# A change to a kernel

A Trainium2 kernel in raw Bass. Each change is traced through the code before it is run; then its result is given, and at the end why.

## The inputs

From the reference program:

~~~python
D_MODEL = 1024
BATCH = 1
SEQ = 512
DEPTH = 1
D_MIX = D_MODEL
D_A = D_MIX // 2
D_B = D_MIX - D_A
HEAD_A = 64
G_A = D_A // HEAD_A
HEAD_B = 64
H_B = D_B // HEAD_B
CHUNK = 128
DECAY_RANK = 64
ICLR_RANK = 64
LN_EPS = 1e-5
GN_EPS = 64e-5
ALPHA = (2 * DEPTH) ** 0.25
BETA = (8 * DEPTH) ** -0.25
N_COLS_A = 3 * D_A
N_COLS_B = 4 * D_B + DECAY_RANK + ICLR_RANK
N_COLS = N_COLS_A + N_COLS_B
DEPTH_2 = 2
N_MIXERS = 2
N_MLA = (DEPTH_2 + 1) // 2
N_HGRN = DEPTH_2 // 2
MLA_HEADS = 8
MLA_Q_LORA = 512
MLA_KV_LORA = 256
MLA_NOPE = 128
MLA_ROPE = 64
MLA_V = 128
ROPE_BASE = 10000.0
ATTN_BLOCK = 128
HGRN_HEADS = 8
HGRN_DK = D_MODEL // HGRN_HEADS
HGRN_DV = D_MODEL // HGRN_HEADS
HGRN_CHUNK = 32
D_FF = 4 * D_MODEL
EPS = 1e-6
_drawn_inputs = setup_inputs
def setup_inputs(seed=0):
    out = dict(first_inputs(seed))
    for name, value in second_inputs(seed + 1).items():
        if name != "x":
            out[name + "_2"] = value
    return out
def setup_inputs(seed=0):
    import zlib
    import numpy as np
    out = dict(_drawn_inputs(seed))
    spreads = {}
    factors = {'ln_v_g': 7.281,
     'ln_v_b': 28.845,
     'gn_g': 4.516,
     'gn_b': 3.895,
     'hgrn_lb_logits_2': 8.0,
     'b_spatial': 3.641}
    for name, (base, spread) in spreads.items():
        noise = np.random.default_rng([zlib.crc32(name.encode()), seed]).standard_normal(out[name].shape)
        drawn = base * np.exp(spread * noise) if base else spread * noise
        out[name] = __import__('jax').numpy.asarray(drawn.astype(out[name].dtype))
    for name, factor in factors.items():
        out[name] = (out[name] * factor).astype(out[name].dtype)
    return out
~~~

## The kernel

This version passes the check below. Parts that the changes do not touch are left out, as marked.

~~~python
from contextlib import ExitStack
import numpy as np
import concourse.bass as bass
from concourse import mybir
F32 = mybir.dt.float32
F32R = mybir.dt.float32r
I32 = mybir.dt.int32
ALU = mybir.AluOpType
ACT = mybir.ActivationFunctionType
AX = mybir.AxisListType.X
P = 128
def block_kernel(nc, x, c, w_ada, b_ada, w_in, mu_b, ln_v_g, ln_v_b, w_spatial, b_spatial, w0, w_up, a0, a_up,
# ... lines 13 to 15 left out
    T, D = x.shape[1], x.shape[2]
    KT = D // P
    TT = T // P
    DA = D // 2
    JA = DA // P
    HB = 64
    NH = DA // HB
# ... lines 23 to 36 left out
    with ctx:
        base = -(-nc.sbuf_base // 32) * 32
        ctx.enter_context(nc.sbuf_tensor("arena", [P, 206 * 256], F32))
        placed = {}
        def at(name, kb, shape, dt=F32):
            placed[name] = nc.alloc_sbuf_tensor_at(name, shape, dt, offset=base + int(kb * 1024))
            return placed[name]
        def sem(name):
            return ctx.enter_context(nc.semaphore(name))
# ... lines 46 to 49 left out
        AH = at("act_high", 40, [P, KT, T], F32R)
        AL = at("act_low", 56, [P, KT, T], F32R)
# ... lines 52 to 54 left out
        TMP = [at(f"tmp{n}", 120 + 2 * n, [P, T]) for n in range(6)]
# ... lines 56 to 60 left out
        BONES = at("head_ones", 139, [P, P])
        COL = at("cols", 139.5, [P, 192])
        MOD = at("mod", 140.25, [P, 24])
        SMALL = at("small", 140.375, [P, 96])
        CST = at("consts", 140.75, [P, 8])
# ... lines 66 to 70 left out
        VC = at("v_centred", 181, [P, TT * NH, HB])
        VFM = at("v_feature", 181, [P, JA, T])
        VSQ = at("v_sq", 191, [P, TT * NH, HB])
        U = at("u_act", 141, [P, JA, T])
        SG = at("gate_a", 149, [P, JA, T])
        WSP = at("w_spatial_sb", 157, [P, NH, P])
        WSPT = at("w_spatial_t", 161, [P, NH, P])
        LVG = at("ln_v_gain", 165, [P, DA])
        LVB = at("ln_v_bias", 167, [P, DA])
        BSP = at("b_spatial_sb", 169, [P, JA, P])
        WUA = at("w_up_a_up", 171, [P, DA])
        RKVG = at("rkvg", 72, [P, 4 * JA, T])
        WAD = at("wd_ad", 104, [P, T])
        PR = at("p_shift", 106, [P, 2, T + 2])
        CS = at("decay_sum", 149, [P, JA, T])
        SIG = at("decay_sig", 157, [P, JA, T])
        ICL = at("iclr_a", 173, [P, JA, T])
        KKN = at("kk_norm", 181, [P, JA, T])
        SQB = at("sq_bulk", 40, [P, JA, T])
# ... lines 90 to 102 left out
        S = at("state", 113.25, [P, JA, CH])
        FS = at("state_decay", 114.25, [P, 3, JA])
        MSKSD = at("mask_sd", 114.5, [P, CH])
        SEL = at("head_select", 201, [P, JA, NH])
        SELT = at("head_spread", 201.5, [NH, JA, P])
        HST = at("head_stats", 203.5, [NH, T])
# ... lines 109 to 169 left out
        WHZ = at("w_high_z", 153, [P, 8, P], F32R)
        WLZ = at("w_low_z", 157, [P, 8, P], F32R)
        LBS = at("hg_bounds", 204.5, [P, 3 * HEADS])
# ... lines 173 to 178 stand in the diff
        DEVC = at("dev_cols", 140.5, [P, TT])
        RSTDC = at("rstd_cols", 140.53125, [P, TT])
        PREC = at("pre_cols", 140.5625, [P, TT])
        PRES = at("pre_scales", 140.59375, [P, TT])
        PB = [ctx.enter_context(nc.psum_tensor(f"bank{n}", [P, 512], F32)) for n in range(8)]
# ... lines 184 to 207 left out
        def col(name, j=0, n=1, p0=0, p1=P):
            return COL[p0:p1, col_of[name] + j:col_of[name] + j + n]
# ... lines 210 to 212 left out
        B0 = A0 + 3 * JA
        O0 = B0 + 4 * JA + 1
# ... lines 215 to 242 left out
        bc_loaded = sem("bc_loaded")
# ... lines 244 to 246 left out
        w_hi, w_lo = sem("w_hi"), sem("w_lo")
        job_done = sem("job_done")
# ... lines 249 to 254 left out
        free = {n: sem("free_" + n) for n in ("a", "b", "o", "mi", "h", "mo", "f0", "g", "go", "f1")}
        v_turned = sem("v_turned")
        v_gelu, v_ms, v_sd, v_ready = sem("v_gelu"), sem("v_ms"), sem("v_sd"), sem("v_ready")
        wsp_t, wsp_r, sp_done, u_ready, oa_ready = (sem("wsp_t"), sem("wsp_r"), sem("sp_done"), sem("u_ready"),
                                                    sem("oa_ready"))
        wsp_masked = sem("wsp_masked")
# ... lines 261 to 267 stand in the diff
        ch_exp, ch_vs, ch_ops, ch_g, ch_t, ch_nd, ch_tok = (sem("ch_" + n) for n in ("exp", "vs", "ops", "g", "t",
                                                                                     "nd", "tok"))
        pw_pe, pw_dve, pw_act, in_pe, in_dve, in_act = (sem(n) for n in ("pw_pe", "pw_dve", "pw_act", "in_pe",
                                                                         "in_dve", "in_act"))
        mv_done, mv_read = sem("mv_done"), sem("mv_read")
        z_done, z_read, u_done, u_read, s_new, y_done, y_read = (
            sem("z_done"), sem("z_read"), sem("u_done"), sem("u_read"), sem("s_new"), sem("y_done"), sem("y_read"))
# ... lines 275 to 305 left out
        def add_tile_squares(engine, use):
            for k in range(1, KT):
                engine.wait_ge(pre_sq, use * KT + k + 1)
                engine.tensor_tensor(SQA[:, :], (M[:, 0, :] if k == 1 else SQA[:, :]), M[:, k, :], ALU.add)
# ... lines 310 to 315 stand in the diff
            step(0, 0, None, None, None, None)
            step(1, 1, 0, 0, None, None)
            with engine.Fori(0, (NCH - 2) // 3) as g:
# ... lines 319 to 322 left out
        w_in_v = w_in.rearrange("(k p) n -> p k n", p=P)
# ... lines 324 to 334 left out
        def _(sp):
            sp.dma_start(CSIL[:, 0:KT], c.rearrange("a (p j) -> (a p) j", j=KT)).then_inc(c_loaded, 16)
            for n in range(6):
                if n >= 2:
                    sp.wait_ge(ada_part, n - 1)
                if n == 4:
                    for j in range(2):
                        sp.dma_start(WR[:, j, :, :], w_in_v[:, :, j * P:(j + 1) * P]).then_inc(w_loaded[j], 16)
                sp.dma_start(ADA[:, n % 2], ada_v[:, :, n * T:(n + 1) * T]).then_inc(ada_loaded[n % 2], 16)
            def load(c0, src, r=0, kt=8, m=P):
# ... lines 345 to 354 stand in the diff
            for j in range(QL + KVL):
                load(I0 + j, mla_in_v[:, :, j * P:(j + 1) * P])
            load(H0 - 1, mla_in_v[:, :, (QL + KVL) * P:(QL + KVL) * P + ROPE], m=ROPE)
            with sp.Fori(0, HEADS) as h:
                load(H0, uq_v[:, :, bass.ds(h * (NOPE + ROPE), NOPE)], h * 4, kt=QL)
                load(H0 + 1, uq_v[:, :, bass.ds(h * (NOPE + ROPE) + NOPE, ROPE)], h * 4, kt=QL, m=ROPE)
                load(H0 + 2, ukv_v[:, :, bass.ds(h * 2 * P, P)], h * 4, kt=KVL)
                load(H0 + 3, ukv_v[:, :, bass.ds(h * 2 * P + P, P)], h * 4, kt=KVL)
# ... lines 363 to 383 left out
            for h in range(2):
                for a in range(2):
                    sp.wait_ge((out_h, out_r)[a], HALF_T * (h + 1))
                    sp.dma_start(out_v[:, HALF_T * h:HALF_T * (h + 1), a * T:(a + 1) * T],
                                 OTOK[:, HALF_T * h:HALF_T * (h + 1), a * T:(a + 1) * T]).then_inc(stored, 16)
            sp.wait_ge(stored, 64)
        @block.gpsimd
        def _(gp):
# ... lines 392 to 421 left out
            gp.dma_start(WSP[:, :, :], w_spatial.rearrange("g t s -> t g s")).then_inc(bc_loaded, 16)
            gp.dma_start(LVG[:, :], ln_v_g.rearrange("g d -> (g d)").partition_broadcast(P)).then_inc(bc_loaded, 16)
            gp.dma_start(LVB[:, :], ln_v_b.rearrange("g d -> (g d)").partition_broadcast(P)).then_inc(bc_loaded, 16)
            for a in range(2):
                gp.dma_start(BSP[a * HB:(a + 1) * HB, :, :],
                             b_spatial.rearrange("(j a) t -> a j t", a=2)[a].partition_broadcast(HB))\
                    .then_inc(bc_loaded, 16)
            gp.dma_start(WUA[0:64, :], w_up).then_inc(bc_loaded, 16)
            gp.dma_start(WUA[64:128, :], a_up).then_inc(bc_loaded, 16)
            gp.wait_ge(bc_loaded, 16 * 7)
            gp.affine_select(out=WSP[:, :, :], in_=WSP[:, :, :], compare_op=ALU.is_ge, fill=0.0, base=0,
                             pattern=[[0, NH], [-1, P]], channel_multiplier=1).then_inc(wsp_masked, 1)
            def low(c0, r=0, kt=8, m=P):
                gp.wait_ge(w_hi, c0 + 1 + r)
                gp.tensor_tensor(WL[:, c0 % 2, 0:kt, 0:m], WR[:, c0 % 2, 0:kt, 0:m],
                                 WH[:, c0 % 2, 0:kt, 0:m].bitcast(F32), ALU.subtract).then_inc(w_lo, 1)
# ... lines 438 to 455 left out
            def boundary(b, c0):
                for c in range(c0 + KT - 2, c0 + KT + 3):
                    low_x(c, c0)
# ... lines 459 to 468 stand in the diff
            for j in range(JA):
                for a in range(2):
                    gp.memset(SEL[a * HB:(a + 1) * HB, j, 2 * j + a:2 * j + a + 1], 1.0)
                    gp.drain()
            sel_f = SELT[:, :, :].rearrange("h j p -> h (j p)")
            gp.affine_select(out=sel_f, in_=sel_f, compare_op=ALU.is_ge, fill=0.0, base=0,
                             pattern=[[1, JA * P]], channel_multiplier=-HB)
# ... lines 476 to 482 stand in the diff
            gp.drain()
            for half in range(2):
                rows_ = MSKG[half * CH:(half + 1) * CH, :]
                gp.affine_select(out=rows_[:, 0:CH], in_=rows_[:, 0:CH], compare_op=ALU.is_gt, fill=0.0,
                                 base=0, pattern=[[1, CH]], channel_multiplier=-1)
# ... lines 488 to 493 stand in the diff
                                 pattern=[[-1, CH]], channel_multiplier=1)
                md = MSKD[half * CH:(half + 1) * CH, :].rearrange("p (b t) -> p b t", t=16)
                gp.affine_select(out=md, in_=md, compare_op=ALU.is_gt, fill=1.0, base=0,
                                 pattern=[[16, CH // 16], [0, 16]], channel_multiplier=-1)
                gp.drain()
# ... lines 499 to 505 stand in the diff
            gp.memset(CMASK[:, :], 0.0)
            gp.drain()
            gp.affine_select(out=CMASK[:, :], in_=CMASK[:, :], compare_op=ALU.is_ge, fill=NEG, base=0,
                             pattern=[[-1, P]], channel_multiplier=1).then_inc(const_pool, 1)
            for j in range(QL + KVL):
                low(I0 + j)
# ... lines 512 to 559 left out
        def _(pe):
            def job(c0, r, fr, n, kt=8, m=P, hi=AH, lo=AL, k0=0, token_major=False, ready=None):
                s = c0 % 2
                pe.wait_ge(w_lo, c0 + 1 + r)
                pe.wait_ge(fr, n)
                if not token_major:
                    for k in range(kt):
                        if ready is not None:
                            pe.wait_ge(ready[0], ready[1] + k + 1)
                        for w, a in ((WH, hi), (WH, lo), (WL, hi)):
                            mm = pe.matmul(PB[s][0:m, :], w[:, s, k, 0:m], a[:, k0 + k, :],
                                           start=(k == 0 and w is WH and a is hi), stop=(k == kt - 1 and w is WL))
                else:
                    for t in range(TT):
                        for k in range(kt):
                            for w, a in ((WH, hi), (WH, lo), (WL, hi)):
                                mm = pe.matmul(PB[s][:, t * P:(t + 1) * P], a[:, k0 + k, t * P:(t + 1) * P],
                                               w[:, s, k, :], start=(k == 0 and w is WH and a is hi),
                                               stop=(k == kt - 1 and w is WL))
                mm.then_inc(job_done, 1)
# ... lines 580 to 608 left out
            def part(c, bank_credit, use, k0, k1, hi=AH, lo=AL):
# ... lines 610 to 617 left out
                if k1 == KT:
                    mm.then_inc(job_done, 1)
# ... lines 620 to 631 left out
            with pe.Fori(0, JA // 2) as i:
                for s in range(2):
                    job(A0 + 2 * JA + s, i * 2, free["a"], i * 2 + s + 1 + 2 * JA)
# ... lines 635 to 638 left out
                    mm = pe.transpose(PB[4 + j][:, t * P:(t + 1) * P], VFM[:, j, t * P:(t + 1) * P], IDENT[:, :])
                mm.then_inc(v_turned, 1)
            pe.wait_ge(wsp_masked, 1)
# ... lines 642 to 683 stand in the diff
            def hs(h, bank):
                return PB[bank][h % 2 * HB:h % 2 * HB + HB, h // 2 * HB:(h // 2 + 1) * HB]
            def each(bank, left, right):
                for h, j, p in heads():
                    mm = pe.matmul(hs(h, bank), left[p:p + HB, j, :], right[p:p + HB, j, :], start=True, stop=True)
# ... lines 689 to 770 left out
            pe.wait_ge(y_read, NCH + 1)
# ... lines 772 to 778 left out
            pe.wait_ge(hs_rs, 2)
            for j in range(JA):
                pe.matmul(PB[2 + j][:, :], SELT[:, j, :], HST[:, :], start=True, stop=True).then_inc(hs_sp, 1)
            def half_job(c, c0, bank, h, hi, lo, passes, hooks=None, k0=0, k1=KT, first=None, last=None):
                wh, wl = weights(c, c0)
                for k in range(k0, k1):
                    if first is not None:
                        pe.wait_ge(first[0], first[1] + k + 1)
# ... lines 787 to 814 left out
            def tail(b, c0, fr, f0, n_act, hi, lo, ending=False):
# ... lines 816 to 820 left out
                for k in range(WHOLE, KT):
                    if k > WHOLE:
                        pe.wait_ge(fr, f0 + 3 + k - 1)
                    half_job(c0 + k, c0, tail_bank(c0, k, 1), 1, hi, lo, all_passes, last=lo,
                             hooks={2: lambda: token_stat(b, 0, n_act)} if k == WHOLE else None)                        .then_inc(job_done, 1)
                    if k == WHOLE:
                        token_spread(b, 0)
            def head(b, c0, fr, f0, n_act):
# ... lines 829 to 843 left out
                for k in range(KT):
                    for i in range(3):
                        half_job(c1 + i, c0, head_bank(c1, i), 1, AH, AL, hi_passes, k0=k, k1=k + 1,
                                 first=ready(act_hi, 1) if i == 0 else None)
                for i in range(3):
                    half_job(c1 + i, c0, head_bank(c1, i), 1, AH, AL, lo_pass, last=AL,
                             first=ready(act_lo, 1) if i == 0 else None).then_inc(job_done, 1)
            def after_head(c0, fr, f0, hook=None):
# ... lines 852 to 861 left out
                mm.then_inc(job_done, 1)
# ... lines 863 to 1001 left out
            def hgrn(n, o, second=False):
                if second:
# ... lines 1004 to 1008 left out
                    mm.then_inc(job_done, 1)
# ... lines 1010 to 1104 left out
        def _(act):
# ... lines 1106 to 1108 left out
            act.activation(CSIL[:, KT:2 * KT], CSIL[:, 0:KT], ACT.Silu).then_inc(c_ready, 1)
            def high(c0, r=0, kt=8, m=P):
                act.wait_ge(w_loaded[c0 % 2], (c0 // 2 + 1) * 16 + r * 8)
                if c0 >= 2:
                    act.wait_ge(job_done, c0 - 1 + r)
                act.activation(WH[:, c0 % 2, 0:kt, 0:m], WR[:, c0 % 2, 0:kt, 0:m], ACT.Copy).then_inc(w_hi, 1)
            for k in range(KT):
                act.wait_ge(x_turned, k + 1)
                act.activation(XH[:, k, :], PB[k % 6][:, :], ACT.Copy).then_inc(x_read, 1)
# ... lines 1118 to 1122 left out
            for k in range(KT):
                act.activation(AH[:, k, :], XH[:, k, :], ACT.Identity, scale=MOD[:, KT + k:KT + k + 1],
                               bias=MOD[:, k:k + 1]).then_inc(act_hi, 1)
            for i in range(3 * JA):
                if i:
                    high(A0 + i + 1)
                act.wait_ge(job_done, A0 + i + 1)
                if i < JA:
                    act.activation(U[:, i, :], PB[(A0 + i) % 2][:, :], ACT.Gelu_apprx_tanh).then_inc(free["a"], 1)
# ... lines 1132 to 1137 left out
                        act.sem_inc(v_gelu, 1)
                else:
                    act.activation(SG[:, i - 2 * JA, :], PB[(A0 + i) % 2][:, :], ACT.Silu).then_inc(free["a"], 1)
# ... lines 1141 to 1182 stand in the diff
                act.activation(EL[:, :, :], CS[:, :, t0], ACT.Exp, scale=-KAPPA)
                act.activation(ENL[:, :, :], CS[:, :, t0], ACT.Exp, scale=KAPPA)
# ... lines 1185 to 1190 stand in the diff
                                   RKVG[:, 2 * JA:3 * JA, bass.ds(k * CH, CH)], ACT.Copy)
                act.drain()
                act.sem_inc(ch_vs, 1)
            def step(k1, s1, k2, s2, k3, s3):
                if k1 is not None:
                    act.wait_ge(ch_ops, k1 + 1)
                    prepare(following(k1))
# ... lines 1198 to 1206 left out
                    act.activation(X1T[:, :, :].rearrange(flat), PB[2][:, 0:JA * CH], ACT.Copy).then_inc(pw_act, 1)
# ... lines 1208 to 1214 left out
                if k1 is not None:
                    act.wait_ge(mv_done, k1 + 1)
                    act.activation(ZS[s1][:, :, :].rearrange(flat), PB[0][:, 0:JA * CH], ACT.Copy).then_inc(mv_read, 1)
                if k1 is not None:
                    act.wait_ge(pw_pe, k1 * 4 + 2)
                    act.activation(X1T[:, :, :].rearrange(flat), PB[2][:, 0:JA * CH], ACT.Copy).then_inc(pw_act, 1)
                if k2 is not None:
                    act.wait_ge(in_pe, k2 * 4 + 3)
                    act.activation(F2[:, :, :].rearrange(flat), PB[5][:, 0:JA * CH], ACT.Copy).then_inc(in_act, 1)
                if k3 is not None:
                    act.wait_ge(s_new, k3 + 2)
                    act.activation(YT[:, :, bass.ds(k3 * CH, CH)],
                                   PB[7][:, 0:JA * CH].rearrange("p (j t) -> p j t", j=JA), ACT.Copy)\
                        .then_inc(y_read, 1)
# ... lines 1229 to 1237 stand in the diff
            high(O0 + 1)
            act.wait_ge(hs_rs, 2)
            for k in range(KT):
                if k >= JA:
                    act.wait_ge(ob_ready, k - JA + 1)
                src = U[:, k, :] if k < JA else CS[:, k - JA, :]
                act.activation(AH[:, k, :], src, ACT.Copy).then_inc(act_hi, 1)
# ... lines 1245 to 1252 left out
            act.activation(R2[:, :], PB[2][:, :], ACT.Copy, scale=1.0 / D).then_inc(ln_act, 1)
# ... lines 1254 to 1257 left out
            act.activation(R2[:, :], PB[3][:, :], ACT.Sqrt, scale=1.0 / D, bias=CST[:, 0:1]).then_inc(ln_act, 1)
            norms, squares = [0], [0]
            def squares_of(src, n, ready, first):
                for k in range(n):
                    squares[0] += 1
                    if ready is not None:
                        act.wait_ge(ready, first + k)
                    act.wait_ge(nm_sq, squares[0])
                    act.activation(TMP[(squares[0] - 1) % 2][:, :], src[:, k, :], ACT.Square).then_inc(nm_act, 1)
# ... lines 1267 to 1297 left out
            for k in range(QL + KVL):
# ... lines 1299 to 1302 left out
                act.activation(CQH[:, k, :], CQ[:, k, :], ACT.Copy, scale=g).then_inc(cqh_ready, 1)
            def step(n, sn, o, so, last=False):
                def exponentials(q):
                    w = (q + 1) * P
                    act.wait_ge(h_mx, o * TT + q + 1)
                    act.activation(PRB[q][:, 0:w], PB[SBANK[q]][:, 0:w], ACT.Exp, scale=SCALE,
                                   bias=SMALL[:, 8 + q:9 + q], accum_out=SMALL[:, 16 + q:17 + q])
                    act.drain()
                    act.sem_inc(h_exp, 1)
                def turned(q):
                    act.wait_ge(h_pt, o * TT + q + 1)
                    act.activation(PT[:, q % 2, 0:q + 1, :].rearrange("p b s -> p (b s)"),
                                   PB[4 + q % 2][:, 0:(q + 1) * P], ACT.Copy).then_inc(h_ptr, 1)
# ... lines 1316 to 1323 left out
                if n is not None:
                    act.wait_ge(job_done, n * 4 + H0 + 1)
                    act.activation(QN[sn][:, :], PB[H0 % 2][:, :], ACT.Copy).then_inc(h_q, 1)
# ... lines 1327 to 1335 left out
                if n is not None:
                    act.wait_ge(job_done, n * 4 + H0 + 3)
                    act.activation(KN[sn][:, :], PB[H0 % 2][:, :], ACT.Copy).then_inc(h_q, 1)
# ... lines 1339 to 1341 left out
                if n is not None:
                    act.wait_ge(job_done, n * 4 + H0 + 4)
# ... lines 1344 to 1350 left out
            def high_x(c, c0, done=None):
                act.wait_ge(w_loaded[c % 2], (c // 2 + 1) * 16)
                if done is not None:
                    act.wait_ge(job_done, done)
                act.activation(weights(c, c0)[0][:, :, :], WR[:, c % 2, :, :], ACT.Copy).then_inc(w_hi, 1)
            outs = [0]
            def square_out(k, cols, bank=None):
# ... lines 1358 to 1361 left out
                dst = TMP[(squares[0] - 1) % 2] if bank is None else bank
                act.activation(dst[:, cols], M[:, k, cols], ACT.Square).then_inc(nm_act, 1)
            def boundary(b, c0, gains, scaled=False, prefetched=True):
                whole = slice(0, T)
                last = gains is None
                def dev(h):
# ... lines 1368 to 1371 left out
                    else:
                        for t in range(h * HALF_T, (h + 1) * HALF_T):
                            act.activation(DEVC[:, t:t + 1], PB[2][:, t:t + 1], ACT.Sqrt, scale=PRES[:, t:t + 1],
                                           bias=CST[:, 3:4])
# ... lines 1376 to 1422 left out
            def mlp(l, j0):
# ... lines 1424 to 1438 left out
                def hidden(q, i, s, bank=None):
                    act.wait_ge(job_done, j0 + 1 + s + q * 2 * KT + i * 2)
# ... lines 1441 to 1466 left out
            def hgrn(n, o, second=False):
# ... lines 1468 to 1473 left out
                if n is not None:
                    act.wait_ge(free["g"], n * 4 + 3)
                    act.activation(FG[:, :], TG[2][:, :], ACT.Sigmoid).then_inc(g_sig, 1)
# ... lines 1477 to 1483 left out
                    act.activation(QG[:, :], TG[1][:, :], ACT.Silu).then_inc(g_sig, 1)
# ... lines 1485 to 1503 left out
                if o is not None:
# ... lines 1505 to 1507 left out
                    act.activation(OSD[:, :], OSD[:, :], ACT.Exp, scale=-0.5).then_inc(g_sd, 1)
                    act.wait_ge(free["g"], o * 4 + 6)
                    act.activation(GG[:, :], TG[3][:, :], ACT.Silu).then_inc(g_gate, 1)
# ... lines 1511 to 1534 left out
        def _(dve):
            def bc(ap, n):
                return ap.unsqueeze(2).broadcast_to([ap.shape[0], ap.shape[1], n])
            def bc1(ap, n):
                return ap.unsqueeze(1).broadcast_to([ap.shape[0], n, ap.shape[1]])
            def tt(out_, a, b, op):
                return dve.tensor_tensor(out_, a, b, op)
            def stt(out_, a, sc, b, op0, op1):
                return dve.scalar_tensor_tensor(out=out_, in0=a, scalar=sc, in1=b, op0=op0, op1=op1)
            def after(signal, n=1):
                dve.drain()
                dve.sem_inc(signal, n)
            MUL, ADD, SUB = ALU.mult, ALU.add, ALU.subtract
# ... lines 1548 to 1574 left out
            for k in range(KT):
# ... lines 1576 to 1579 left out
                tt(AL[:, k, :], t[:, :], AH[:, k, :].bitcast(F32), SUB).then_inc(act_lo, 1)
            weigh(4)
            weigh(5)
            dve.wait_ge(ada_done, 6)
            tt(MOD[:, 2 * KT:3 * KT], PB[6][:, 2 * KT:3 * KT], col("b_ada", 2 * KT, KT), ADD).then_inc(gate_ready, 1)
# ... lines 1585 to 1590 stand in the diff
                                PB[4 + j][:, :].rearrange("p (t f) -> p t f", t=TT))
            dve.drain()
            dve.tensor_reduce(SMALL[:, 0:32], VTOK[:, :, :], AX, ADD)
# ... lines 1594 to 1679 stand in the diff
                stt(AR[slot][:, :, 0:CH], KKN[:, :, t0], -1.0, EX[:, :, :], MUL, MUL)
                tt(AR[slot][:, :, CH:P], R_[:, :, t0], EL[:, :, :], MUL)
                for p in (0, CH):
                    tt(BK[p:p + CH, :, p:p + CH], ICL[p:p + CH, :, t0], ENL[p:p + CH, :, :], MUL)
                    tt(BK[p:p + CH, :, CH - p:P - p], K_[p:p + CH, :, t0], ENL[p:p + CH, :, :], MUL)
            def copied(dst, bank, signal):
                dve.tensor_copy(dst[:, :, :].rearrange(flat), PB[bank][:, 0:JA * CH]).then_inc(signal, 1)
# ... lines 1687 to 1689 left out
            def step(k1, s1, k2, s2, k3, s3):
# ... lines 1691 to 1694 left out
                if k1 is not None:
# ... lines 1696 to 1702 left out
                    for a in range(2):
                        half = slice(a * CH, (a + 1) * CH)
# ... lines 1705 to 1720 left out
                if k3 is not None:
                    dve.wait_ge(u_done, k3 + 1)
                    for a in range(2):
                        half = slice(a * CH, (a + 1) * CH)
# ... lines 1725 to 1730 left out
                if k1 is not None:
# ... lines 1732 to 1734 left out
                    for a in range(2):
                        half = slice(a * CH, (a + 1) * CH)
# ... lines 1737 to 1747 left out
                if k1 is not None:
                    dve.tensor_copy(FS[:, (s1 + 1) % 3, :], EL[:, :, CH - 1])
                    after(ch_ops)
                if k1 is not None:
                    dve.wait_ge(pw_pe, k1 * 4 + 3)
                    added(TD, 3, TD, pw_dve)
                if k2 is not None:
                    dve.drain()
# ... lines 1756 to 1764 stand in the diff
                stt(YT[:, j, :], PB[2 + j][:, :], -1.0 / HB, YT[:, j, :], MUL, ADD)
            dve.drain()
            tt(SQB[:, :, :], YT[:, :, :], YT[:, :, :], MUL)
            after(gn_dve)
            dve.wait_ge(hs_sd, 2)
            dve.reciprocal(HST[:, :], HST[:, :])
            after(hs_rs)
            def low_out(k):
                src = U[:, k, :] if k < JA else CS[:, k - JA, :]
                dve.wait_ge(act_hi, 8 * USE["out"] + k + 1)
                tt(AL[:, k, :], src, AH[:, k, :].bitcast(F32), SUB).then_inc(act_lo, 1)
# ... lines 1776 to 1778 left out
            for j in range(JA):
                dve.wait_ge(hs_sp, JA + j + 1)
                tt(KKN[:, j, :], YT[:, j, :], PB[2 + j][:, :], MUL)
                dve.drain()
                dve.tensor_scalar(KKN[:, j, :], KKN[:, j, :], col("gn_g", j), col("gn_b", j), MUL, ADD)
                dve.drain()
# ... lines 1785 to 1790 stand in the diff
            low_out(2 * JA - 1)
            for k in range(KT):
                dve.wait_ge(job_done, O0 + k + 1)
                stt(M[:, k, :], PB[(O0 + k) % 2][:, :], MOD[:, 2 * KT + k:2 * KT + k + 1], XH[:, k, :], MUL, ADD)\
# ... lines 1795 to 1802 left out
            for k in range(KT):
                tt(M[:, k, :], M[:, k, :], R2[:, :], SUB).then_inc(ln_sub, 1)
# ... lines 1805 to 1827 left out
            def boundary(b, c0, fr, layer, which, adding=False):
# ... lines 1829 to 1872 left out
                for k in range(WHOLE):
                    dve.wait_ge(job_done, c0 + k + 1)
# ... lines 1875 to 1888 left out
                dve.wait_ge(job_done, c0 + WHOLE + 1)
# ... lines 1890 to 1892 left out
                dve.wait_ge(job_done, c0 + KT - 1)
# ... lines 1894 to 1896 left out
                dve.wait_ge(job_done, c0 + KT)
# ... lines 1898 to 1939 left out
            for k in range(QL + KVL):
# ... lines 1941 to 1950 left out
                dve.wait_ge(job_done, I0 + k + 1)
# ... lines 1952 to 1959 left out
            def latents(k0, n, norm, r):
                for k in range(n + 1):
# ... lines 1962 to 1964 left out
                    if k:
                        dve.wait_ge(cqh_ready, k0 + k)
                        stt(CQL[:, k0 + k - 1, :], CQ[:, k0 + k - 1, :], col(norm, k - 1),
                            CQH[:, k0 + k - 1, :].bitcast(F32), MUL, SUB).then_inc(cq_lo, 1)
            inverse(TMP[3])
            latents(0, QL, "q_norm", TMP[3])
            dve.wait_ge(job_done, H0)
# ... lines 1972 to 1979 left out
            def step(n, sn, o, so, last=False):
                def row_max(q):
# ... lines 1982 to 1988 left out
                    dve.tensor_scalar(SMALL[:, 8 + q:9 + q], SMALL[:, q:q + 1], -SCALE, None, MUL).then_inc(h_mx, 1)
# ... lines 1990 to 2005 left out
                if n is not None:
                    dve.wait_ge(job_done, n * 4 + H0 + 2)
# ... lines 2008 to 2041 left out
            def mlp(l, j0):
# ... lines 2043 to 2045 left out
                def up(q):
                    with dve.Fori(0, KT // 2) as i:
                        for s in range(2):
# ... lines 2049 to 2053 left out
                            tt(HL[:, bass.ds(i * 2 + s, 1), :], TMP[4 + s][:, :].rearrange("p (a t) -> p a t", a=1),
                               HH[:, bass.ds(i * 2 + s, 1), :].bitcast(F32), SUB).then_inc(m_hidlo, 1)
# ... lines 2056 to 2172 left out
def kernel(**inputs):
# ... lines 2174 to 2177 left out
    half = 32
# ... lines 2179 to 2186 left out
~~~

## The check

Each version is built for the chip and then run in the instruction-level simulator with its race detector on. The run must end, and the outputs must be finite and agree with the reference within bounds. A version can fail by a data race, a semaphore race, a deadlock, NaN or inf, wrong values, a read of memory that it has not written, or a refusal by the build. The simulator fills memory that was never written with NaN and refuses most reads of bytes that still belong to an earlier tile.

## Change 1, to the kernel above

~~~diff
--- before.py
+++ after.py
@@ -173,6 +173,7 @@
         LBH = at("hg_bound", 204.75, [P, 2])
         LNSQ = at("ln_squares", 88, [P, KT, T])
         BON = at("bonus", 120, [P, JA, T])
+        SQP = at("sq_prep", 120, [P, JA, T])
         FC = at("inv_freq_sb", 205, [ROPE, 1])
         OTOK = at("out_tok", 88, [P, TT, D])
         DIAG = at("rstd_diag", 134, [P, TT, P])
@@ -261,7 +262,7 @@
         p_copied, p_free = sem("p_copied"), sem("p_free")
         lr_tanh, lr_done, lr_sig = sem("lr_tanh"), sem("lr_done"), sem("lr_sig")
         sel_ready, hs_sd, hs_rs, hs_sp = (sem(n) for n in ("sel_ready", "head_sd", "head_rstd", "head_spread_done"))
-        decay_ready = sem("decay_ready")
+        decay_ready, kn_read = sem("decay_ready"), sem("kn_read")
         kk_sq, kk_ss, rk_ready, rk_done, bulk_ready = (sem("kk_sq"), sem("kk_ss"),
                                                               sem("rk_ready"), sem("rk_done"), sem("bulk_ready"))
         g_silu = sem("g_silu")
@@ -310,6 +311,9 @@
                 engine.drain()
             engine.sem_inc(nm_dve, 1)
         SBANK = (2, 3, 7, 2)
+        DECAY_BANK, RATE_BANK, SPREAD_BANK, BONUS_BANK = (6, 7, 2, 3), (4, 5, 6, 7), (3, 4, 5, 6), (7, 2, 3, 4)
+        LOWR, KEYS, RECV, VALS, GATE = 4 * JA, JA, 0, 2 * JA, 3 * JA
+        MIXES = [LOWR] + [first + j for first in (KEYS, RECV, VALS, GATE) for j in range(JA)]
         def following(k):
             return (k + 1) & (NCH - 1)
         def rwkv_pipeline(engine, step):
@@ -345,10 +349,11 @@
                 if c0 >= 2:
                     sp.wait_ge(w_lo, c0 - 1 + r)
                 sp.dma_start(WR[:, c0 % 2, 0:kt, 0:m], src).then_inc(w_loaded[c0 % 2], 16)
-            with sp.Fori(1, (O0 - 1) // 2) as i:
+            with sp.Fori(1, B0 // 2) as i:
                 for s in range(2):
                     load(A0 + 2 + s, w_in_v[:, :, bass.ds(i * 2 * P + s * P, P)], (i - 1) * 2)
-            load(O0 - 1, w_in_v[:, :, (O0 - 1) * P:O0 * P])
+            for n, m in enumerate(MIXES):
+                load(B0 + n, w_in_v[:, :, (B0 + m) * P:(B0 + m + 1) * P])
             with sp.Fori(0, KT // 2) as i:
                 for s in range(2):
                     load(O0 + s, w_out_v[:, :, bass.ds(i * 2 * P + s * P, P)], i * 2)
@@ -459,10 +464,6 @@
                 low_half(b, 0)
                 low_half(b, 1)
                 low_x(c0 + KT + 3, c0)
-            with gp.Fori(0, O0 // 2) as i:
-                for s in range(2):
-                    low(s, i * 2)
-            low(O0 - 1)
             gp.memset(SEL[:, :, :], 0.0)
             gp.memset(SELT[:, :, :], 1.0)
             gp.drain()
@@ -476,7 +477,14 @@
             gp.drain()
             gp.affine_select(out=sel_f, in_=sel_f, compare_op=ALU.is_gt, fill=0.0, base=HB,
                              pattern=[[-1, JA * P]], channel_multiplier=HB).then_inc(sel_ready, 1)
-            gp.wait_ge(p_free, 2 + 4 * JA + 1)
+            with gp.Fori(0, B0 // 2) as i:
+                for s in range(2):
+                    low(s, i * 2)
+            low(B0)
+            low(B0 + 1)
+            low(B0 + 2)
+            gp.drain()
+            gp.wait_ge(p_free, 2)
             gp.memset(MSKG[:, :], 1.0)
             gp.memset(MSKS[:, :], 1.0)
             gp.memset(MSKD[:, :], 0.0)
@@ -488,6 +496,8 @@
                 gp.affine_select(out=rows_[:, CH:2 * CH], in_=rows_[:, CH:2 * CH], compare_op=ALU.is_ge,
                                  fill=0.0, base=0, pattern=[[1, CH]], channel_multiplier=-1)
                 gp.drain()
+            low(B0 + 3)
+            gp.drain()
             for half in range(2):
                 ms = MSKS[half * CH:(half + 1) * CH, :]
                 gp.affine_select(out=ms, in_=ms, compare_op=ALU.is_gt, fill=0.0, base=0,
@@ -499,7 +509,11 @@
                 gp.affine_select(out=md, in_=md, compare_op=ALU.is_ge, fill=0.0, base=15,
                                  pattern=[[16, CH // 16], [0, 16]], channel_multiplier=-1)
                 gp.drain()
+                low(B0 + 4 + half)
+                gp.drain()
             gp.tensor_tensor(MSKSD[:, :], MSKS[:, :], MSKD[:, :], ALU.mult).then_inc(const_pool, 1)
+            for c in range(B0 + 6, O0):
+                low(c)
             with gp.Fori(0, KT // 2) as i:
                 for s in range(2):
                     low(O0 + s, i * 2)
@@ -642,42 +656,66 @@
             for g in range(NH):
                 mm = pe.transpose(PB[2 + g // 4][:, (g % 4) * P:(g % 4 + 1) * P], WSP[:, g, :], IDENT[:, :])
             mm.then_inc(wsp_t, 1)
-            with pe.Fori(0, 2 * JA) as i:
-                for s in range(2):
-                    job(B0 + s, i * 2, free["b"], i * 2 + s + 1)
-            job(O0 - 1, 0, free["b"], 4 * JA + 1)
-            pe.wait_ge(wsp_r, 1)
-            pe.wait_ge(v_ready, 1)
-            for j in range(JA):
-                for t in range(TT):
-                    for a in range(2):
-                        g = 2 * j + a
-                        mm = pe.matmul(PB[2 + j][a * HB:(a + 1) * HB, t * P:(t + 1) * P],
-                                       VC[:, t * NH + g, :], WSPT[:, g, :], start=True, stop=True)
-                mm.then_inc(sp_done, 1)
-            pe.wait_ge(lr_tanh, 1)
-            for j in range(JA):
-                mm = pe.matmul(PB[(6 + j) % 8][:, :], WUA[0:64, j * P:(j + 1) * P], WAD[0:64, :],
-                               start=True, stop=True)
-                mm.then_inc(lr_done, 1)
-            pe.wait_ge(oa_ready, 1)
-            for j in range(JA):
-                mm = pe.matmul(PB[2 + j][:, :], WUA[64:128, j * P:(j + 1) * P], WAD[64:128, :],
-                               start=True, stop=True)
-                mm.then_inc(lr_done, 1)
-            pe.wait_ge(kk_sq, 1)
-            pe.wait_ge(lr_sig, 2)
-            pe.wait_ge(sel_ready, 1)
-            for j in range(JA):
-                mm = pe.matmul(PB[6][0:NH, :], SEL[:, j, :], SQB[:, j, :], start=(j == 0), stop=(j == JA - 1))
-            mm.then_inc(kk_ss, 1)
-            pe.wait_ge(rk_ready, 1)
-            for j in range(JA):
-                mm = pe.matmul(PB[2 + j][:, :], BONES[:, :], SQB[:, j, :], start=True, stop=True)
-            mm.then_inc(rk_done, 1)
-            pe.wait_ge(hs_rs, 1)
-            for j in range(JA):
-                pe.matmul(PB[(6 + j) % 8][:, :], SELT[:, j, :], HST[:, :], start=True, stop=True).then_inc(hs_sp, 1)
+            def mix_jobs(n0, n1):
+                for n in range(n0, n1):
+                    job(B0 + n, 0, free["b"], n + 1)
+            def spatial():
+                pe.wait_ge(wsp_r, 1)
+                pe.wait_ge(v_ready, 1)
+                for j in range(JA):
+                    for t in range(TT):
+                        for a in range(2):
+                            g = 2 * j + a
+                            mm = pe.matmul(PB[2 + j][a * HB:(a + 1) * HB, t * P:(t + 1) * P],
+                                           VC[:, t * NH + g, :], WSPT[:, g, :], start=True, stop=True)
+                    mm.then_inc(sp_done, 1)
+            def decay_up():
+                pe.wait_ge(lr_tanh, 1)
+                for j in range(JA):
+                    if j >= 2:
+                        pe.wait_ge(oa_ready, j - 1)
+                    pe.matmul(PB[DECAY_BANK[j]][:, :], WUA[0:64, j * P:(j + 1) * P], WAD[0:64, :],
+                              start=True, stop=True).then_inc(lr_done, 1)
+            def rate_up():
+                pe.wait_ge(oa_ready, JA)
+                for j in range(JA):
+                    if j >= 2:
+                        pe.wait_ge(lr_sig, j - 1)
+                    pe.matmul(PB[RATE_BANK[j]][:, :], WUA[64:128, j * P:(j + 1) * P], WAD[64:128, :],
+                              start=True, stop=True).then_inc(lr_done, 1)
+            def key_norm():
+                pe.wait_ge(sel_ready, 1)
+                pe.wait_ge(lr_sig, 3)
+                pe.wait_ge(kk_sq, 1)
+                for j in range(JA):
+                    mm = pe.matmul(PB[2][0:NH, :], SEL[:, j, :], SQP[:, j, :], start=(j == 0), stop=(j == JA - 1))
+                mm.then_inc(kk_ss, 1)
+            def key_spread():
+                pe.wait_ge(lr_sig, 2 * JA - 1)
+                pe.wait_ge(hs_rs, 1)
+                for j in range(JA):
+                    pe.matmul(PB[SPREAD_BANK[j]][:, :], SELT[:, j, :], HST[:, :], start=True, stop=True)\
+                        .then_inc(hs_sp, 1)
+            def bonus_sum():
+                pe.wait_ge(rk_ready, 1)
+                pe.wait_ge(lr_sig, 2 * JA)
+                pe.wait_ge(hs_sd, 1)
+                pe.wait_ge(kn_read, 2)
+                for j in range(JA):
+                    mm = pe.matmul(PB[BONUS_BANK[j]][:, :], BONES[:, :], SQP[:, j, :], start=True, stop=True)
+                mm.then_inc(rk_done, 1)
+            mix_jobs(0, 6)
+            spatial()
+            mix_jobs(6, 8)
+            decay_up()
+            mix_jobs(8, 9)
+            rate_up()
+            key_norm()
+            mix_jobs(9, 12)
+            key_spread()
+            mix_jobs(12, 14)
+            bonus_sum()
+            mix_jobs(14, 4 * JA + 1)
             pe.wait_ge(bulk_ready, 1)
             def heads():
                 return [(h, h // 2, (h % 2) * HB) for h in range(NH)]
@@ -1141,42 +1179,6 @@
             act.drain()
             act.sem_inc(u_ready, 1)
             act.sem_inc(free["b"], 2)
-            def shifted(i, s):
-                high(B0 + 1 + s, i * 2)
-                act.wait_ge(job_done, B0 + 1 + s + i * 2)
-                act.wait_ge(p_free, i * 2 + s + 1)
-                act.activation(PR[:, s, 1:T + 1], PB[(B0 + s) % 2][:, :], ACT.Copy).then_inc(p_copied, 1)
-                act.drain()
-                act.sem_inc(free["b"], 1)
-            shifted(0, 0)
-            act.wait_ge(v_ms, 1)
-            act.activation(SMALL[:, 64:96], SMALL[:, 32:64], ACT.Sqrt, scale=1.0 / HB, bias=CST[:, 0:1])\
-                .then_inc(v_sd, 1)
-            shifted(0, 1)
-            with act.Fori(1, 2 * JA) as i:
-                for s in range(2):
-                    shifted(i, s)
-            high(O0)
-            act.wait_ge(job_done, O0)
-            act.wait_ge(p_free, 4 * JA + 1)
-            act.activation(PR[:, 0, 1:T + 1], PB[(O0 - 1) % 2][:, :], ACT.Copy).then_inc(p_copied, 1)
-            act.wait_ge(p_free, 2 + 4 * JA + 1)
-            act.activation(WAD[0:64, :], WAD[0:64, :], ACT.Tanh).then_inc(lr_tanh, 1)
-            for j in range(JA):
-                act.wait_ge(lr_done, j + 1)
-                act.activation(SIG[:, j, :], PB[(6 + j) % 8][:, :], ACT.Sigmoid, bias=col("w0", j))
-            act.drain()
-            act.sem_inc(lr_sig, 1)
-            for j in range(JA):
-                act.wait_ge(lr_done, JA + j + 1)
-                act.activation(ICL[:, j, :], PB[2 + j][:, :], ACT.Sigmoid, bias=col("a0", j))
-            act.drain()
-            act.sem_inc(lr_sig, 1)
-            act.activation(RKVG[:, 3 * JA:4 * JA, :], RKVG[:, 3 * JA:4 * JA, :], ACT.Silu).then_inc(g_silu, 1)
-            act.wait_ge(kk_ss, 1)
-            act.activation(HST[:, :], PB[6][0:NH, :], ACT.Sqrt, bias=CST[0:NH, 1:2]).then_inc(hs_sd, 1)
-            act.wait_ge(decay_ready, 1)
-            act.sem_inc(y_read, 1)
             flat = "p h s -> p (h s)"
             def prepare(k):
                 t0 = bass.ds(k * CH, CH)
@@ -1185,6 +1187,38 @@
                 act.activation(EX[:, :, :], SIG[:, :, t0], ACT.Exp, scale=-KAPPA)
                 act.drain()
                 act.sem_inc(ch_exp, 1)
+            def shifted(n):
+                high(B0 + n + 1)
+                act.wait_ge(job_done, B0 + n + 1)
+                act.wait_ge(p_free, n + 1)
+                act.activation(PR[:, n % 2, 1:T + 1], PB[(B0 + n) % 2][:, :], ACT.Copy).then_inc(p_copied, 1)
+                act.drain()
+                act.sem_inc(free["b"], 1)
+            for n in range(4 * JA + 1):
+                shifted(n)
+                if n == 1:
+                    act.wait_ge(p_free, 3)
+                    act.activation(WAD[0:64, :], WAD[0:64, :], ACT.Tanh).then_inc(lr_tanh, 1)
+                elif n == 2:
+                    act.wait_ge(v_ms, 1)
+                    act.activation(SMALL[:, 64:96], SMALL[:, 32:64], ACT.Sqrt, scale=1.0 / HB, bias=CST[:, 0:1])\
+                        .then_inc(v_sd, 1)
+                elif n == 7:
+                    for j in range(JA):
+                        act.wait_ge(lr_done, j + 1)
+                        act.activation(SIG[:, j, :], PB[DECAY_BANK[j]][:, :], ACT.Sigmoid, bias=col("w0", j))\
+                            .then_inc(lr_sig, 1)
+                elif n == 8:
+                    for j in range(JA):
+                        act.wait_ge(lr_done, JA + j + 1)
+                        act.activation(ICL[:, j, :], PB[RATE_BANK[j]][:, :], ACT.Sigmoid, bias=col("a0", j))\
+                            .then_inc(lr_sig, 1)
+                    act.wait_ge(kk_ss, 1)
+                    act.activation(HST[:, :], PB[2][0:NH, :], ACT.Sqrt, bias=CST[0:NH, 1:2]).then_inc(hs_sd, 1)
+                elif n == 4 * JA - 2:
+                    act.wait_ge(decay_ready, 1)
+                    prepare(0)
+            act.sem_inc(y_read, 1)
             def values(k):
                 for half in range(2):
                     act.activation(VS[:, :, half * CH:(half + 1) * CH],
@@ -1229,9 +1263,10 @@
                 if k1 is not None:
                     act.wait_ge(pw_pe, k1 * 4 + 3)
                     act.activation(X1T[:, :, :].rearrange(flat), PB[2][:, 0:JA * CH], ACT.Copy).then_inc(pw_act, 1)
-            prepare(0)
             values(0)
             rwkv_pipeline(act, step)
+            act.wait_ge(p_free, 2 + 4 * JA + 1)
+            act.activation(RKVG[:, 3 * JA:4 * JA, :], RKVG[:, 3 * JA:4 * JA, :], ACT.Silu).then_inc(g_silu, 1)
             act.wait_ge(gn_pe, 2)
             act.activation(HST[:, :], PB[6][0:NH, :], ACT.Sqrt, scale=1.0 / HB, bias=CST[0:NH, 2:3])\
                 .then_inc(hs_sd, 1)
@@ -1585,6 +1620,15 @@
             dve.tensor_scalar(XH[:, :, :], XH[:, :, :], ALPHA, None, MUL)
             dve.memset(PR[:, :, 0:1], 0.0)
             after(p_free, 2)
+            def mix(n):
+                s, m = n % 2, MIXES[n]
+                dve.wait_ge(p_copied, n + 1)
+                tt(TMP[4 + s][:, :], PR[:, s, 0:T], PR[:, s, 1:T + 1], SUB)
+                dve.drain()
+                stt(WAD[:, :] if m == LOWR else RKVG[:, m, :], TMP[4 + s][:, :], col("mu", m), PR[:, s, 1:T + 1],
+                    MUL, ADD)
+                dve.drain()
+                dve.sem_inc(p_free, 1)
             for j in range(JA):
                 dve.wait_ge(v_turned, j + 1)
                 dve.tensor_copy(VTOK[:, :, :].rearrange("p (t g) d -> p t (g d)", t=TT)[:, :, j * P:(j + 1) * P],
@@ -1594,86 +1638,87 @@
             dve.drain()
             dve.tensor_scalar(SMALL[:, 0:32], SMALL[:, 0:32], 1.0 / HB, None, MUL)
             dve.drain()
+            mix(0)
             tt(VC[:, :, :], VTOK[:, :, :], bc(SMALL[:, 0:32], HB), SUB)
             dve.drain()
             tt(VSQ[:, :, :], VC[:, :, :], VC[:, :, :], MUL)
             dve.drain()
+            mix(1)
             dve.tensor_reduce(SMALL[:, 32:64], VSQ[:, :, :], AX, ADD).then_inc(v_ms, 1)
-            dve.wait_ge(v_sd, 1)
-            dve.reciprocal(SMALL[:, 64:96], SMALL[:, 64:96])
-            dve.drain()
-            tt(VC[:, :, :], VC[:, :, :], bc(SMALL[:, 64:96], HB), MUL)
-            dve.drain()
-            dve.wait_ge(bc_loaded, 16 * 7)
-            vt = VC[:, :, :].rearrange("p (t g) d -> p t (g d)", t=TT)
-            tt(vt, vt, bc1(LVG[:, :], TT), MUL)
-            dve.drain()
-            tt(vt, vt, bc1(LVB[:, :], TT), ADD).then_inc(v_ready, 1)
             dve.wait_ge(wsp_t, 1)
             for a in range(2):
                 dve.tensor_copy(WSPT[:, 4 * a:4 * a + 4, :].rearrange("p g t -> p (g t)"), PB[2 + a][:, :])
             after(wsp_r)
-            def mix(s, dst, mu):
-                tt(TMP[4 + s][:, :], PR[:, s, 0:T], PR[:, s, 1:T + 1], SUB)
-                dve.drain()
-                stt(dst, TMP[4 + s][:, :], mu, PR[:, s, 1:T + 1], MUL, ADD)
-                dve.drain()
-                dve.sem_inc(p_free, 1)
-            for i in range(4 * JA):
-                dve.wait_ge(p_copied, i + 1)
-                mix(i % 2, RKVG[:, i, :], col("mu", i))
-            dve.wait_ge(p_copied, 4 * JA + 1)
-            mix(0, WAD[:, :], col("mu", 4 * JA))
+            mix(2)
+            dve.wait_ge(v_sd, 1)
+            dve.reciprocal(SMALL[:, 64:96], SMALL[:, 64:96])
+            dve.drain()
+            tt(VC[:, :, :], VC[:, :, :], bc(SMALL[:, 64:96], HB), MUL)
+            dve.drain()
+            mix(3)
+            dve.wait_ge(bc_loaded, 16 * 7)
+            vt = VC[:, :, :].rearrange("p (t g) d -> p t (g d)", t=TT)
+            tt(vt, vt, bc1(LVG[:, :], TT), MUL)
+            dve.drain()
+            mix(4)
+            tt(vt, vt, bc1(LVB[:, :], TT), ADD).then_inc(v_ready, 1)
+            mix(5)
             dve.wait_ge(u_ready, 1)
+            tt(U[:, :, :], U[:, :, :], SG[:, :, :], MUL)
+            mix(6)
             for j in range(JA):
                 dve.wait_ge(sp_done, j + 1)
                 t = TMP[4 + j % 2]
                 tt(t[:, :].rearrange("p (c t) -> p c t", c=TT), PB[2 + j][:, :].rearrange("p (c t) -> p c t", c=TT),
-                   bc1(BSP[:, j, :], TT), ADD)
-                tt(U[:, j, :], U[:, j, :], SG[:, j, :], MUL)
+                   bc1(BSP[:, j, :], TT), ADD).then_inc(oa_ready, 1)
                 dve.drain()
                 tt(U[:, j, :], U[:, j, :], t[:, :], MUL)
-                dve.drain()
-            dve.sem_inc(oa_ready, 1)
+            dve.drain()
+            mix(7)
             R_, K_, V_, G_ = (RKVG[:, n * JA:(n + 1) * JA, :] for n in range(4))
             for j in range(JA):
                 dve.tensor_scalar(KKN[:, j, :], K_[:, j, :], col("k_k", j), None, MUL)
             dve.drain()
-            tt(SQB[:, :, :], KKN[:, :, :], KKN[:, :, :], MUL).then_inc(kk_sq, 1)
-            dve.wait_ge(lr_sig, 1)
+            tt(SQP[:, :, :], KKN[:, :, :], KKN[:, :, :], MUL).then_inc(kk_sq, 1)
+            mix(8)
+            dve.wait_ge(lr_sig, JA)
             for j in range(JA):
                 dve.tensor_tensor_scan(CS[:, j, :], RSET[:, :], SIG[:, j, :], 0.0, MUL, ADD)
             dve.drain()
             tt(SIG[:, :, :], CS[:, :, :], SIG[:, :, :], SUB).then_inc(decay_ready, 1)
-            dve.wait_ge(lr_sig, 2)
+            mix(9)
+            dve.wait_ge(hs_sd, 1)
+            dve.reciprocal(HST[:, :], HST[:, :])
+            after(hs_rs)
+            mix(10)
+            dve.wait_ge(lr_sig, 2 * JA)
             for j in range(JA):
                 t = TMP[4 + j % 2]
                 dve.tensor_scalar(t[:, :], ICL[:, j, :], 1.0, col("k_a", j), SUB, MUL)
                 dve.drain()
                 stt(K_[:, j, :], t[:, :], 1.0, K_[:, j, :], ADD, MUL)
             dve.drain()
-            dve.wait_ge(kk_ss, 1)
+            mix(11)
             for j in range(JA):
-                stt(SQB[:, j, :], R_[:, j, :], col("r_k", j), K_[:, j, :], MUL, MUL)
+                dve.wait_ge(hs_sp, j + 1)
+                tt(KKN[:, j, :], KKN[:, j, :], PB[SPREAD_BANK[j]][:, :], MUL).then_inc(kn_read, 1)
+            mix(12)
+            for j in range(JA):
+                stt(SQP[:, j, :], R_[:, j, :], col("r_k", j), K_[:, j, :], MUL, MUL)
             after(rk_ready)
-            dve.wait_ge(hs_sd, 1)
-            dve.reciprocal(HST[:, :], HST[:, :])
-            after(hs_rs)
+            tt(ICL[:, :, :], KKN[:, :, :], ICL[:, :, :], MUL)
+            mix(13)
             dve.wait_ge(rk_done, 1)
             for j in range(JA):
-                tt(BON[:, j, :], PB[2 + j][:, :], V_[:, j, :], MUL)
-            for j in range(JA):
-                dve.wait_ge(hs_sp, j + 1)
-                tt(KKN[:, j, :], KKN[:, j, :], PB[(6 + j) % 8][:, :], MUL)
-            dve.drain()
-            tt(ICL[:, :, :], KKN[:, :, :], ICL[:, :, :], MUL)
+                tt(BON[:, j, :], PB[BONUS_BANK[j]][:, :], V_[:, j, :], MUL)
+            mix(14)
             dve.memset(S[:, :, :], 0.0)
             tt(ID2[:, :], IDENT[:, 0:CH], IDENT[:, CH:P], ADD)
-            dve.wait_ge(g_silu, 1)
             dve.wait_ge(const_pool, 1)
             dve.drain()
             dve.sem_inc(bulk_ready, 1)
             dve.sem_inc(s_new, 1)
+            mix(15)
             flat = "p h s -> p (h s)"
             def operands(k, slot):
                 t0 = bass.ds(k * CH, CH)
@@ -1756,9 +1801,11 @@
                     dve.wait_ge(in_pe, k2 * 4 + 4)
                     added(TTM, 5, Y1, in_dve)
             dve.wait_ge(ch_exp, 1)
+            dve.wait_ge(job_done, O0)
             operands(0, 0)
             dve.tensor_copy(FS[:, 0, :], EL[:, :, CH - 1])
             after(ch_ops)
+            mix(4 * JA)
             rwkv_pipeline(dve, step)
             dve.wait_ge(gn_pe, 1)
             for j in range(JA):
@@ -1785,6 +1832,8 @@
                 tt(KKN[:, j, :], KKN[:, j, :], BON[:, j, :], ADD)
                 if j:
                     low_out(JA + j - 1)
+                else:
+                    dve.wait_ge(g_silu, 1)
                 dve.drain()
                 tt(CS[:, j, :], KKN[:, j, :], G_[:, j, :], MUL)
                 after(ob_ready)
~~~

### Trace

1. Hunks in order.
- `SQP` is a new name at 120 KB, the same bytes as `BON` and TMP[0..3].
- `kn_read` is a new semaphore. Bank tables and `MIXES` reorder the B jobs: low rank, keys, receptance, values, gate.
- SP loads jobs 2..11 in a Fori, then 12..28 through `MIXES`.
- GpSimd builds SEL/SELT first, interleaves the masks with `low`, and waits for `p_free` 2 instead of 19.
- PE interleaves B jobs with spatial, decay, rate, norm, spread and bonus products.
- ACT uses a static `shifted(n)`, moves `prepare(0)` to n = 14, moves `y_read` after the loop, and runs the gate Silu after the pipeline.
- DVE spreads `mix(n)` through its work and raises `bulk_ready` before `mix(15)`. It waits for `job_done` O0 before `operands(0, 0)`, with `mix(16)` after `ch_ops`. `g_silu` is awaited late.

2. Job numbering. JA = 4, and the code's ids give B0 = 12 and O0 = 29 with A0 = 0. SP covers 2..11 (i = 1..5), then 12..28. GpSimd covers 0..11, 12, 13, 14, 15, 16, 17, 18..28. ACT's `high` reaches 12 in the A loop, and `shifted(n)` gives 13..29. PE takes n = 0..16. Every job appears once and in order. `load(B0 + n, ... (B0 + m) * P ...)` and `col("mu", m)` use the same m, and the destination is WAD for m = 16, so the permutation is consistent.

3. PR and banks 0/1. DVE gives `p_free` 2, then one per mix. `shifted(n)` waits for n + 1, so n - 1 mixes are finished and slot n%2 is free. Job n waits for `free["b"]` n + 1. With the initial 2, job n - 2 is evicted. At n = 16 it needs 17, hence evictions 0..14. The job-to-job guard is exact.

4. Does the start deadlock? Tanh waits for `p_free` 3, after `mix(0)`, which needs only `p_copied` 1. `v_ms` at n = 2 follows `mix(1)`, which needs `p_copied` 2. `mix(2)` needs `p_copied` 3, incremented before ACT waits for `v_ms`. GpSimd's `p_free` 2 comes from the PR memset. DVE reaches `v_ready` after `mix(4)`, and PE has issued n = 0..5 by then. `mix(6)` needs job 6, issued after spatial, which needs only `v_ready`. No cycle.

5. Middle. `decay_up` follows job 7. Banks 6, 7 are free, and banks 2, 3 wait for `oa_ready` 1, 2, each attached to the DVE read of that bank. ACT writes SIG after `shifted(7)`. `rate_up` waits for `oa_ready` 4 for banks 4, 5, then `lr_sig` 1, 2 for banks 6, 7. `key_norm` in bank 2 waits for `lr_sig` 3, the sigmoid of DECAY_BANK[2]. `key_spread` uses 3, 4, 5, 6 and waits for `lr_sig` 7, which covers decay bank 3 and rate banks 4, 5, 6. `bonus_sum` uses 7, 2, 3, 4 and waits for `lr_sig` 8, `hs_sd` 1 and `kn_read` 2, the spread reads of banks 3 and 4. All closed.

6. Later cycle test. `mix(9)` needs job 9, behind `key_norm`, behind `kk_sq`, which precedes `mix(8)`. `mix(11)` needs job 11, before `key_spread`. `mix(12)` needs job 12, after `key_spread`, whose `hs_rs` precedes `mix(10)`. `mix(13)` needs job 13, before `bonus_sum`. `mix(14)` needs job 14, after `bonus_sum`, whose `rk_ready` follows `mix(12)`. It progresses.

7. SBUF aliases. SQP is rewritten after `hs_sd`, which follows `kk_ss`. BON overwrites it after `rk_done`. `mix` uses TMP[4] and TMP[5] at 128..132 KB, outside SQP's 8 KiB. SIG (157..165) covers WSP/WSPT, and its first write waits for `lr_done`, a later matmul than spatial; the Trainium skill's TensorE page says matmuls complete in program order. KKN over VC follows `sp_done` 4. CS over SG follows the gated multiply and drains in `mix`.

8. Values and gate. K mixes are n = 1..4 before `k_k`; R mixes are 5..8 before `r_k`; V mixes are 9..12 before BON. `values(0)` follows `p_free` 17, meaning 15 finished mixes. Silu waits for 19, all 17 mixes, and DVE waits for `g_silu` before the first `G_` product. No stale gate.

9. Early writes into reused space. `operands(0, 0)` waits for `job_done` 29, so AR/BK may overlay AH/AL. EL/ENL/EX at n = 14, ID2 and the early masks have left-out addresses, so an overlap with AH, still read by jobs 27 and 28, cannot be decided.

10. Handover of banks 0/1 to the pipeline. Formerly `bulk_ready` came after DVE waited for `p_copied` 17, so every eviction preceded pipeline writes. Now `dve.sem_inc(bulk_ready, 1)` precedes `mix(15)`. `mix(15)` waits for `p_copied` 16, so before `ch_ops` bank 1 (job 27) is evicted. Bank 0 holds job 28. `operands` waits for `job_done` 29, which proves the matmul wrote, not that ACT read. Then `after(ch_ops)` fires, and only afterwards does `mix(16)` wait for `p_copied` 17.

11. Can the PE write bank 0 in that window? `job_done` 29 frees both ACT's `shifted(16)` read of PB[0] and DVE's operands. PE has `bulk_ready` already, and `ch_ops` 1 does not carry ACT's copy. The AR-by-BK product is 128 by 128 per head, eight heads, thus 1024 fp32 columns, or two banks. Printed stages use 2 and 3 for `pw`, 5 for `in`, 7 for the state and 0 for `mv`; banks 0 and 1 are the likely pair. If so, the matmul into PB[0] is unordered against ACT's read, which the Trainium skill's PSUM page calls a collision. The `mv` product alone could be covered by `ch_vs`, raised after `shifted(16)`. The PE step's waits and banks are left out, so a first wait for `ch_vs` or `y_read` could close this.

12. Weighing. The bank tables, job order and mix counts close. The strongest opening is `bulk_ready` and `ch_ops` both released before `p_copied` 17, leaving bank 0 without a printed guard. Second are the early writes with unseen addresses. Both would appear as a data race. The forecast leans slightly to a race on PSUM bank 0 between ACT's last PR copy and the first pipeline product, with a considerable chance that an unseen wait orders it.

Verdict before the run: it fails with a data race (chance of passing: 47 in 100).

### Result

The version passed the check. It also gave the right result on a Trainium2 chip.

## Why change 1 passed

A near version failed with a data race:

~~~text
RaceCondition: Serialization hazard (Pool instruction with Q7 core 4 reading SBUF partitions 64-79 then Pool instruction with Q7 core 0 reading SBUF partitions 64-79): the earlier instruction is Pool instruction #88 and engine Pool is only synchronized with Pool instructions through #87 when the current instruction issues; two Q7 cores both reading, or both writing, the same 16 SBUF partitions at the same time can corrupt data and hang the Pool engine (seen on trn2 hardware). Make the Pool engine wait for the earlier instruction's completion before it issues the current one.
Earlier instruction:
[cut]
~~~

From that version to this one:

~~~diff
--- before.py
+++ after.py
@@ -484,4 +484,5 @@
             low(B0 + 1)
             low(B0 + 2)
+            gp.drain()
             gp.wait_ge(p_free, 2)
             gp.memset(MSKG[:, :], 1.0)
@@ -497,4 +498,5 @@
                 gp.drain()
             low(B0 + 3)
+            gp.drain()
             for half in range(2):
                 ms = MSKS[half * CH:(half + 1) * CH, :]
@@ -509,4 +511,5 @@
                 gp.drain()
                 low(B0 + 4 + half)
+                gp.drain()
             gp.tensor_tensor(MSKSD[:, :], MSKS[:, :], MSKD[:, :], ALU.mult).then_inc(const_pool, 1)
             for c in range(B0 + 6, O0):
~~~

The added Pool order could most easily have broken. `low` works on all 128 partitions, while the mask selects work on `half * CH:(half + 1) * CH`, so half 1 starts at partition 64. Q7 cores are counted from the operand's start: in `low`, core 4 reads partitions 64-79; in a half-1 select, core 0 reads them. The message gives the deciding rule: two cores must not both read the same 16 partitions at once, and Pool must wait for the earlier instruction. The Trainium skill's GPSIMD page also says that consecutive Pool instructions are no barrier between cores.

The near version lacked three `gp.drain()` lines. The message reports core 4, then core 0, on partitions 64-79. The likely pair is `low(B0 + 4)` at the end of half 0, then the half-1 `affine_select` on `MSKS`; the operands are cut, so #88 is not identified. Here the drain after `low(B0 + 4 + half)` separates them. `low(B0 + 2)` already has a printed drain before the first `rows_` select, and half 0 after `low(B0 + 3)` starts at partition 0, so those two drains look redundant for this pair. Removing each alone was not run.

Before the change, the `low` calls for these jobs all came before `SEL` and the masks, and nothing wide was interleaved between the halves.

The trace in hindsight. No step examined Pool neighbours. Step 1 noted that the change interleaves masks with `low`, and step 2 used those calls only to count jobs. Comparing `low(B0 + 4 + half)` with `MSKS[half * CH:(half + 1) * CH, :]` would have shown the change of start partition and the drain between them.

Steps 10 and 11 turned a missing printed guard into the forecast. `bulk_ready` and `ch_ops` can indeed precede ACT's last read of bank 0, but step 11 guessed a product of 1024 columns in banks 0 and 1 without a printed line that writes it there. The printed bank 0 stage is `mv`, and step 11 itself named `ch_vs`, raised by `values(0)` after `shifted(16)`, as a possible guard. The run reported no race there; which wait orders it is not printed. The job numbers, `p_free` and `free["b"]` counts and the bank reuse of steps 2 to 8 recount correctly. Two phrases of step 4 are inexact, though its conclusion stands: `spatial` also waits for `wsp_r`, which DVE raises before `mix(2)`, and `mix(4)` shows only that jobs n = 0..4 have run, while job n = 5 does not depend on `v_ready`. Step 9's aliases remain undecided on the printed lines.

To carry over. When full-width Pool operations are interleaved with ones that start at partition 64, map each operand's partitions to Q7 cores from its own start and look for a completion wait or drain wherever the mapping changes.
